# A change to a kernel

A Trainium2 kernel in raw Bass. Each change is traced through the code before it is run; then its result is given, and at the end why.

## The inputs

From the reference program:

~~~python
D_MODEL = 2048
BATCH = 1
SEQ = 512
DEPTH = 1
CHUNK = 64
Q_BLOCK = 128
EPS = 1e-6
ATT_HEADS = 8
ATT_KV_HEADS = 2
HEAD_DIM = 128
ATT_WIDTH = ATT_HEADS * HEAD_DIM
KV_WIDTH = ATT_KV_HEADS * HEAD_DIM
IDX_HEADS = 16
IDX_DIM = 64
INDEX_TOPK = 256
ROPE_THETA = 500000.0
ROPE_FRACTION = 4
SSM_GROUP_CH = 16
SSM_GROUPS = 32
SSM_WIDTH = SSM_GROUPS * SSM_GROUP_CH
SSM_STATE = 64
DT_MIN = 0.001
DT_MAX = 0.1
N_BRANCH = 2
SPLITS = (ATT_WIDTH, KV_WIDTH, KV_WIDTH, ATT_WIDTH,
          IDX_HEADS * IDX_DIM, IDX_DIM, IDX_HEADS,
          SSM_WIDTH, SSM_WIDTH,
          N_BRANCH * D_MODEL)
IN_WIDTH = sum(SPLITS)
kernel_name = "hybrid_dsa_s5_gated_merge"
_drawn_inputs = setup_inputs
def setup_inputs(seed: int = 0) -> dict:
    key = jax.random.key(seed)
    ks = jax.random.split(key, 20)
    f32 = jnp.float32
    def nrm(k, shape, scale):
        return jax.random.normal(k, shape, f32) * scale
    x = jax.random.normal(ks[0], (BATCH, SEQ, D_MODEL), f32)
    offset = jax.random.randint(ks[1], (BATCH, 1), 0, 4096, dtype=jnp.int32)
    positions = offset + jnp.arange(SEQ, dtype=jnp.int32)[None, :]
    g_norm = 1.0 + nrm(ks[2], (DEPTH, D_MODEL), 0.01)
    w_in = nrm(ks[3], (DEPTH, D_MODEL, IN_WIDTH), D_MODEL ** -0.5)
    b_merge = nrm(ks[4], (DEPTH, N_BRANCH * D_MODEL), 0.01)
    a_re = -0.5 + nrm(ks[5], (DEPTH, SSM_GROUPS, SSM_STATE), 0.01)
    a_im = (math.pi * jnp.arange(SSM_STATE, dtype=f32))[None, None, :] + nrm(ks[6], (DEPTH, SSM_GROUPS, SSM_STATE), 0.01)
    log_dt = jax.random.uniform(ks[7], (DEPTH, SSM_GROUPS), f32, math.log(DT_MIN), math.log(DT_MAX))
    ssm_b_re = nrm(ks[8], (DEPTH, SSM_GROUPS, SSM_STATE, SSM_GROUP_CH), (2 * SSM_GROUP_CH) ** -0.5)
    ssm_b_im = nrm(ks[9], (DEPTH, SSM_GROUPS, SSM_STATE, SSM_GROUP_CH), (2 * SSM_GROUP_CH) ** -0.5)
    ssm_c_re = nrm(ks[10], (DEPTH, SSM_GROUPS, SSM_GROUP_CH, SSM_STATE), SSM_STATE ** -0.5)
    ssm_c_im = nrm(ks[11], (DEPTH, SSM_GROUPS, SSM_GROUP_CH, SSM_STATE), SSM_STATE ** -0.5)
    ssm_d = nrm(ks[12], (DEPTH, SSM_GROUPS, SSM_GROUP_CH), 1.0)
    w_glu = nrm(ks[13], (DEPTH, SSM_WIDTH, SSM_WIDTH), SSM_WIDTH ** -0.5)
    b_glu = nrm(ks[14], (DEPTH, SSM_WIDTH), 0.01)
    w_att_out = nrm(ks[15], (DEPTH, ATT_WIDTH, D_MODEL), ATT_WIDTH ** -0.5)
    w_ssm_out = nrm(ks[16], (DEPTH, SSM_WIDTH, D_MODEL), SSM_WIDTH ** -0.5)
    w_out = nrm(ks[17], (DEPTH, D_MODEL, D_MODEL), D_MODEL ** -0.5)
    g_final = 1.0 + nrm(ks[18], (D_MODEL,), 0.01)
    return {"x": x, "positions": positions, "g_norm": g_norm, "w_in": w_in, "b_merge": b_merge,
            "a_re": a_re, "a_im": a_im, "log_dt": log_dt, "ssm_b_re": ssm_b_re, "ssm_b_im": ssm_b_im,
            "ssm_c_re": ssm_c_re, "ssm_c_im": ssm_c_im, "ssm_d": ssm_d, "w_glu": w_glu, "b_glu": b_glu,
            "w_att_out": w_att_out, "w_ssm_out": w_ssm_out, "w_out": w_out, "g_final": g_final}
def setup_inputs(seed=0):
    import zlib
    import numpy as np
    out = dict(_drawn_inputs(seed))
    spreads = {}
    factors = {'g_norm': 8.0,
     'b_merge': 42.529,
     'a_re': 64.0,
     'a_im': 48.168,
     'log_dt': 49.48,
     'ssm_b_re': 64.0,
     'ssm_b_im': 64.0,
     'ssm_c_re': 64.0,
     'ssm_c_im': 64.0,
     'b_glu': 64.0,
     'g_final': 32.297}
    for name, (base, spread) in spreads.items():
        noise = np.random.default_rng([zlib.crc32(name.encode()), seed]).standard_normal(out[name].shape)
        drawn = base * np.exp(spread * noise) if base else spread * noise
        out[name] = __import__('jax').numpy.asarray(drawn.astype(out[name].dtype))
    for name, factor in factors.items():
        out[name] = (out[name] * factor).astype(out[name].dtype)
    return out
~~~

## The kernel

This version passes the check below. Parts that the changes do not touch are left out, as marked.

~~~python
from contextlib import ExitStack
import concourse.bass as bass
import numpy as np
from concourse import mybir
F32 = mybir.dt.float32
F32R = mybir.dt.float32r
I32 = mybir.dt.int32
ALU = mybir.AluOpType
ACT = mybir.ActivationFunctionType
AX_X = mybir.AxisListType.X
P = 128
SEQ = 512
D = 2048
TOK = SEQ // P
KD = D // P
# ... lines 16 to 18 left out
IDX_HEADS, IDX_DIM, TOPK, CHUNK = 16, 64, 128, 64
THETA = 500000.0
GROUPS, GCH, STATE = 32, 16, 64
SSM_W = GROUPS * GCH
PAIRS = GROUPS // 2
QUADS = PAIRS // 4
WIDTHS = (ATT_W, KV_W, KV_W, ATT_W, IDX_HEADS * IDX_DIM, IDX_DIM, IDX_HEADS, SSM_W, SSM_W, 2 * D)
COL_Q, COL_K, COL_V, COL_AG, COL_QI, COL_KI, COL_WI, COL_U, COL_SG, COL_MERGE = (
# ... lines 27 to 32 stand in the diff
ROUND = 1.5 * 2.0 ** 23
# ... lines 34 to 36 left out
SEGMENTS = [("kidx", 1, 1), ("qidx", 8, 1), ("k", 2, 1), ("v", 2, 1), ("q", 8, 1), ("attgate", 8, 1), ("u", 4, 1),
            ("attout", 8, 2), ("merge0", 16, 1), ("ssmgate", 4, 1), ("glu", 1, 4), ("merge1_first", 2, 1),
            ("ssmout", 4, 4), ("merge1", 14, 1), ("out", 16, 1)]
EARLY = 2
PER_UNIT = {name: k for name, _, k in SEGMENTS}
UNIT0, TILE0 = {}, {}
_u = _t = 0
for _name, _n, _k in SEGMENTS:
    UNIT0[_name], TILE0[_name] = _u, _t
    _u, _t = _u + _n, _t + _n * _k
ITEMS_PER_UNIT = 4
ATT_STEPS = {("attgate", 6): range(0, 5), ("attgate", 7): range(5, 10),
# ... lines 49 to 51 left out
    for _ in range(3):
# ... lines 53 to 60 left out
    half = HD // 8
# ... lines 62 to 64 left out
    half = IDX_DIM // 8
# ... lines 66 to 71 left out
    parity = (row[:, None] // GCH) % 2 == (row[None, :] // STATE)
    return {"c_cols": freq, "c_ident": np.eye(P, dtype=np.float32), "c_parity": parity.astype(np.float32)}
def hybrid_kernel(nc, x, positions, g_norm, w_in, b_merge, a_re, a_im, log_dt, b_re, b_im, c_re, c_im, d_skip,
                  w_glu, b_glu, w_att_out, w_ssm_out, w_out, g_final, c_cols, c_ident, c_parity, out):
    w_in_v = w_in[0].rearrange("(k p) n -> p k n", p=P)
    w_att_v = w_att_out[0].rearrange("(k p) n -> p k n", p=P)
    w_ssm_v = w_ssm_out[0].rearrange("(k p) n -> p k n", p=P)
    w_glu_v = w_glu[0].rearrange("(k p) n -> p k n", p=P)
    w_out_v = w_out[0].rearrange("(k p) n -> p k n", p=P)
    x_v = x[0].rearrange("(t p) d -> t p d", p=P)
    out_v = out[0].rearrange("(t p) d -> t p d", p=P)
    with ExitStack() as ctx:
        base = -(-nc.sbuf_base // 32) * 32
        cursor = [base]
        def region(size):
            at = cursor[0]
            cursor[0] += size
            return at
        def at(name, offset, shape, dt=F32):
            return nc.alloc_sbuf_tensor_at(name, [P] + shape, dt, offset=offset)
# ... lines 92 to 100 stand in the diff
        g_cols = at("g_cols", region(160), [40])
        small = at("small", region(KB), [256])
        par = at("par", region(18 * 64), [18, PAIRS])
# ... lines 104 to 106 left out
        def take(name, shape, dt=F32):
            size = int(np.prod(shape)) * 4
            here = o[0]
# ... lines 110 to 127 left out
        ya = at("ya", r1, [KD, SEQ])
# ... lines 129 to 145 left out
        parity = take("parity", [P])
# ... lines 147 to 178 left out
        gate = at("gate", r4, [2, SEQ])
# ... lines 180 to 183 left out
        banks = [ctx.enter_context(nc.psum_tensor(f"bank{i}", [P, 512], F32)) for i in range(8)]
# ... lines 185 to 193 stand in the diff
        rstd_ready = sem("rstd_ready")
        rms_done, h_turned, h_high, h_low = (sem(n) for n in ("rms_done", "h_turned", "h_high", "h_low"))
        h_ready = sem("h_ready")
        v_step, a_step = sem("v_step"), sem("a_step")
        ang_ready, table_done = sem("ang_ready"), sem("table_done")
        kidx_ready = sem("kidx_ready")
# ... lines 200 to 209 left out
        gate_ready, gate_used = sem("gate_ready"), sem("gate_used")
        s_ready, g_ready, m_high, m_low = sem("s_ready"), sem("g_ready"), sem("m_high"), sem("m_low")
# ... lines 212 to 218 left out
        def tiles_through(u):
            for name, n, k in reversed(SEGMENTS):
                if u >= UNIT0[name]:
                    return TILE0[name] + (u - UNIT0[name] + 1) * k
            return 0
        def q_parts(h):
            i = h // 2
# ... lines 226 to 252 stand in the diff
            for t in range(1, TOK):
                sp.dma_start(xt[:, t, :], x_v[t]).then_inc(x_loaded[t], 16)
            n0 = IDX_DIM + IDX_HEADS
            sp.dma_start(w_raw[:, 0, 0:KD * n0].rearrange("p (k n) -> p k n", k=KD),
# ... lines 257 to 293 stand in the diff
                        sp.dma_start(res[:, t, :], x_v[t]).then_inc(res_loaded, 16)
                    sp.wait_ge(m_low, KD)
                    sp.dma_start(g_last[:, :], g_final.rearrange("(a d) -> a d", a=1).to_broadcast([P, D])
                                 ).then_inc(gf_loaded, 16)
            for t in range(TOK):
                sp.wait_ge(final_done, t + 1)
                sp.dma_start(out_v[t][:, 0:V_COLS], res[:, t, 0:V_COLS]).then_inc(stored, 16)
                sp.wait_ge(final_rest_done, t + 1)
                sp.dma_start(out_v[t][:, V_COLS:D], res[:, t, V_COLS:D]).then_inc(stored, 16)
            sp.wait_ge(stored, 2 * 16 * TOK)
        @block.gpsimd
        def _(pool):
            pool.wait_ge(g_loaded, 16)
# ... lines 307 to 343 stand in the diff
                if t:
                    pool.wait_ge(final_rest_done, t)
                pool.tensor_tensor(rest[:, :], res[:, t, V_COLS:D], g_last[:, V_COLS:D], ALU.mult).then_inc(rest_ready, 1)
        @block.tensor
        def _(pe):
# ... lines 349 to 365 left out
            h_hi = [act_hi[:, k, :] for k in range(KD)]
            h_lo = [act_lo[:, k, :] for k in range(KD)]
# ... lines 368 to 379 stand in the diff
                        out_ap = stream_bank[parity][:, 0:x_hi[0].shape[-1]]
                        product(out_ap, terms, x_hi, x_lo, between).then_inc(tile_done, 1)
                return body
# ... lines 383 to 395 left out
            pe.wait_ge(split_done, 1)
            width = IDX_DIM + IDX_HEADS
            product_high_first(stream_bank[0][0:width, :],
                               [(w_hi[:, 0, k * width:(k + 1) * width], w_lo[:, 0, k * width:(k + 1) * width], k)
                                for k in range(KD)], h_hi, h_lo).then_inc(tile_done, 1)
# ... lines 401 to 417 stand in the diff
                if n == 0:
# ... lines 419 to 429 left out
            for name, count in (("k", 2), ("v", 2), ("q", 8)):
# ... lines 431 to 437 stand in the diff
                        pe.wait_ge(wv_ready, 1)
                        pe.wait_ge(tile_free, TILE0["v"] + KV_HEADS)
# ... lines 440 to 445 left out
            def attention_step(s):
# ... lines 447 to 465 left out
                if s >= 3:
# ... lines 467 to 471 left out
                    for k in range(b + 1):
                        last = nc.tensor.matmul(sum_bank[i % 2][:, 0:P], v_tok[:, k, (h // 4) * HD:(h // 4 + 1) * HD],
# ... lines 474 to 493 stand in the diff
                    nc.tensor.transpose(pair_bank[r][:, q * P:(q + 1) * P],
                                        b_blk[:, r, q, :, :, :].rearrange("p a b c -> p (a b c)"), ident[:, :])
# ... lines 496 to 502 stand in the diff
                if q >= 2 and jj == 0:
# ... lines 504 to 522 left out
            for n in range(PAIRS + QUADS):
                name, i = ("merge0", n) if n < PAIRS else ("ssmgate", n - PAIRS)
                if 1 <= n <= PAIRS:
# ... lines 526 to 540 stand in the diff
                    pe.wait_ge(split_done, u + 1)
# ... lines 542 to 544 left out
                    steps = [(k, t, n) for k in ks for t in (1, 2, 3, 0) for n in range(2)]
                    if c == 7:
                        steps = [(k, t, n) for t in range(TOK) for n in range(2) for k in ks]
                    for k, t, n in steps:
                        if half == 0 and (k, t, n) == (0, 0, 0):
                            pe.wait_ge(tile_free, TILE0["out"])
                        if half == 1 and k == 0:
                            pe.wait_ge(bank_taken, 2 * t + n + 1)
# ... lines 553 to 559 stand in the diff
                        last = nc.tensor.matmul(out_ap, ml, w_hi[:, slot, w], start=False, stop=(k == KD - 1))
                        if k == KD - 1 and (t, n) != (TOK - 1, 1):
                            last.then_inc(bank_done, 1)
                    last.then_inc(tile_done, 1)
        @block.scalar
        def _(act):
            count = [0]
            def link(ins):
# ... lines 568 to 573 stand in the diff
# ... lines 574 to 581 left out
            for t in range(TOK):
                if t + 1 < TOK:
                    rms_of(t + 1)
                for kq in range(4):
                    n = 4 * t + kq
# ... lines 587 to 592 stand in the diff
                                 ACT.Copy).then_inc(tile_free, 1)
            for w in range(2):
# ... lines 595 to 597 left out
# ... lines 598 to 603 stand in the diff
            for i in range(1, 8):
# ... lines 605 to 610 stand in the diff
                    act.dma_start(par[rows, 0, :], a_re[0].rearrange("(j g) p -> g p j", g=2)[g]).then_inc(par_loaded, 16)
                    act.dma_start(par[rows, 1, :], a_im[0].rearrange("(j g) p -> g p j", g=2)[g]).then_inc(par_loaded, 16)
                    act.dma_start(par[rows, 2, :], log_dt.rearrange("o (j g) -> g o j", g=2)[g].to_broadcast([STATE, PAIRS])
# ... lines 614 to 620 stand in the diff
                        act.wait_ge(acc_done, n - 1)
                    nc.scalar.activation(relu[:, n % 2, 0:(b + 1) * P], pair_bank[n % 2][:, 0:(b + 1) * P], ACT.Relu,
                                         scale=IDX_DIM ** -0.5).then_inc(relu_done, 1)
# ... lines 624 to 633 left out
            def attention_step(s):
# ... lines 635 to 641 left out
                if 2 <= s < len(items) + 2:
# ... lines 643 to 647 left out
# ... lines 648 to 657 stand in the diff
# ... lines 658 to 661 left out
# ... lines 662 to 673 stand in the diff
            for r, src in enumerate((b_re, b_im)):
# ... lines 675 to 681 left out
            act.dma_start(parity[:, :], c_parity).then_inc(bc_loaded, 16)
# ... lines 683 to 688 stand in the diff
                    nc.scalar.activation(c_w[:, 1, :, :].rearrange("p q n -> p (q n)"), turn_bank[1][:, :], ACT.Copy, scale=-1.0
# ... lines 690 to 701 left out
            act.wait_ge(tile_done, TILE0["merge0"])
            u_high_part(0)
# ... lines 704 to 709 stand in the diff
                    act.wait_ge(ssm_loaded, 3 * 16)
                act.wait_ge(tile_done, t + 1)
                nc.scalar.activation(gate[:, j % 2, :], stream_bank[t % 2][:, :], ACT.Sigmoid, bias=g_cols[:, j:j + 1]
                                     ).then_inc(tile_free, 1)
# ... lines 714 to 716 left out
                if j + 1 < PAIRS:
# ... lines 718 to 729 stand in the diff
            def merge1_gate(j):
                act.wait_ge(gate_used, KD + j - 1)
                t = merge1_tile(j)
                copy_tile(t, gate[:, j % 2, :], stream_bank[t % 2][:, :], ACT.Sigmoid, bias=g_cols[:, 16 + j:17 + j])
# ... lines 734 to 751 stand in the diff
                nc.scalar.activation(res[:, t, V_COLS:D], rest[:, :], ACT.Copy, scale=small[:, 188 + t:189 + t]
# ... lines 753 to 758 stand in the diff
                        col = 160 + 4 * t + 2 * half + c
                        lo = half * 1024 + c * 512
                        link(nc.scalar.activation(ya[:, 0, :], res[:, t, lo:lo + 512], ACT.Square, accum_out=small[:, col:col + 1]))
# ... lines 762 to 770 left out
        def _(dve):
            v = nc.vector
            count = [0]
            def link(ins):
# ... lines 775 to 780 stand in the diff
# ... lines 781 to 816 left out
# ... lines 817 to 824 stand in the diff
# ... lines 825 to 827 left out
# ... lines 828 to 833 stand in the diff
            dve.wait_ge(table_done, 2)
            link(rotate(k_raw[0:IDX_DIM, :], rot_idx, idx_partner, IDX_DIM))
# ... lines 836 to 840 left out
            for i in range(8):
# ... lines 842 to 847 stand in the diff
                    link(v.tensor_copy(q_parts(h)[high], raw[high]))
                    last = v.tensor_tensor(q_parts(h)[low], raw[high], q_parts(h)[high].bitcast(F32), ALU.subtract)
# ... lines 850 to 874 left out
            for b in range(1, TOK):
                for h in range(IDX_HEADS):
# ... lines 877 to 879 left out
# ... lines 880 to 885 stand in the diff
                            buf = kT[:, unit, :] if unit < 2 else qT[:, unit - 4, :]
                            rotate(buf, rot_head, head_partner).then_inc(qk_ready, 1)
                            dve.wait_ge(qk_ready, unit + 1 if unit < 2 else unit - 1)
# ... lines 889 to 896 stand in the diff
# ... lines 897 to 905 left out
# ... lines 906 to 911 stand in the diff
# ... lines 912 to 925 left out
            for (c_, s_), (c2, s2) in zip(rotors, rotors[1:]):
                tt(p_(T1), c_, c_, ALU.mult)
# ... lines 928 to 933 stand in the diff
# ... lines 934 to 949 left out
                if s >= 3:
# ... lines 951 to 953 left out
                    if b == 0:
# ... lines 955 to 963 stand in the diff
            t_b = b_blk[:, 0, :, :, 0:1, :].rearrange("p q a b c -> p (q a b) c")
            for r, op in ((0, ALU.subtract), (1, ALU.add)):
# ... lines 966 to 968 left out
            for r in range(2):
# ... lines 970 to 978 stand in the diff
# ... lines 979 to 1009 left out
# ... lines 1010 to 1015 stand in the diff
                                b_hi[:, r, :, :].rearrange("p q n -> p (q n)").bitcast(F32), ALU.subtract).then_inc(b_split, 1)
# ... lines 1017 to 1023 left out
            for j in range(PAIRS):
# ... lines 1025 to 1028 left out
                v.tensor_tensor(p0, br, er, ALU.mult)
# ... lines 1030 to 1035 stand in the diff
                    u_low_part((j + 1) // 4)
# ... lines 1037 to 1060 left out
                    e_double(j + 1, 8)
# ... lines 1062 to 1067 stand in the diff
                v.tensor_tensor(s_lo[:, k, :], uT[:, k, :], s_hi[:, k, :].bitcast(F32), ALU.subtract).then_inc(ready, 1)
# ... lines 1069 to 1080 stand in the diff
                dve.wait_ge(m_high, k + 1)
                v.tensor_tensor(m_lo[:, k, :], ya[:, k, :], m_hi[:, k, :].bitcast(F32), ALU.subtract).then_inc(m_low, 1)
            for j in range(KD):
                dve.wait_ge(tile_free, TILE0["ssmout"] + j + 1 if j < EARLY else merge1_tile(j) + 1)
                g_ = gate[:, j % 2, :]
                link(v.tensor_tensor(g_, g_, yb[:, j, :], ALU.mult))
# ... lines 1087 to 1092 stand in the diff
                dve.wait_ge(squares_done, t + 1)
                v.reciprocal(small[:, 188 + t:189 + t], small[:, 184 + t:185 + t]).then_inc(scale_ready, 1)
                dve.wait_ge(scale_ready, t + 1)
                v.scalar_tensor_tensor(res[:, t, 0:V_COLS], res[:, t, 0:V_COLS], small[:, 188 + t:189 + t], g_last[:, 0:V_COLS],
                                       ALU.mult, ALU.mult).then_inc(final_done, 1)
# ... lines 1098 to 1103 stand in the diff
                            dve.wait_ge(tile_done, TILE0["out"] + 8 * half + 8)
# ... lines 1105 to 1126 left out
~~~

## The check

Each version is built for the chip and then run in the instruction-level simulator with its race detector on. The run must end, and the outputs must be finite and agree with the reference within bounds. A version can fail by a data race, a semaphore race, a deadlock, NaN or inf, wrong values, a read of memory that it has not written, or a refusal by the build. The simulator fills memory that was never written with NaN and refuses most reads of bytes that still belong to an earlier tile. The race detector takes semaphore waits and drains, with what follows from them, as order. Queue order serves between TensorE's matmuls and transposes, except in the row-tile case below; on another engine it does not order a compute instruction's write after an earlier compute instruction's read, whatever the distance. It also counts as data races, when nothing orders them, two engines on one PSUM bank and 32-partition quadrant, reads included; two matmuls from different row tiles of one tiling mode into one bank and quadrant; and two Pool instructions in which different Q7 cores both read or both write the same 16 partitions, the cores being counted from each operand's start partition. A wait on an engine's compute instruction covers its earlier compute instructions. Most reads of SBUF or PSUM bytes last written under another tensor's name are refused, padding included.

## Change 1, to the kernel above

~~~diff
--- before.py
+++ after.py
@@ -27,6 +27,7 @@
     int(c) for c in np.cumsum((0,) + WIDTHS[:-1]))
 V_COLS = 1344
 UNIT = 2048
+SLOTS = 3
 REPLACED = -3.4e38
 MASKED = -3.0e38
 TOOK_BELOW = -3.2e38
@@ -92,9 +93,10 @@
         KB = 1024
         act_hi = at("act_hi", region(32 * KB), [KD, SEQ], F32R)
         act_lo = at("act_lo", region(32 * KB), [KD, SEQ], F32R)
-        w_raw = at("w_raw", region(16 * KB), [2, UNIT])
-        w_hi = at("w_hi", region(16 * KB), [2, UNIT], F32R)
-        w_lo = at("w_lo", region(16 * KB), [2, UNIT], F32R)
+        w_at = region(8 * KB * SLOTS)
+        w_raw = at("w_raw", w_at, [SLOTS, UNIT])
+        w_lo = at("w_lo", w_at, [SLOTS, UNIT], F32R)
+        w_hi = at("w_hi", region(8 * KB * SLOTS), [SLOTS, UNIT], F32R)
         uT = at("uT", region(8 * KB), [QUADS, SEQ])
         ident = at("ident", region(KB // 2), [P])
         cols = at("cols", region(32), [6])
@@ -185,9 +187,8 @@
         stream_bank, pair_bank, turn_bank, sum_bank = banks[0:2], banks[2:4], banks[4:6], banks[6:8]
         def sem(name):
             return ctx.enter_context(nc.semaphore(name))
-        raw_loaded = [sem("raw_loaded0"), sem("raw_loaded1")]
+        raw_loaded = [sem(f"raw_loaded{i}") for i in range(SLOTS)]
         high_done, split_done = sem("high_done"), sem("split_done")
-        slot_claimed = sem("slot_claimed")
         tile_done, tile_free = sem("tile_done"), sem("tile_free")
         x_loaded = [sem(f"x_loaded{t}") for t in range(TOK)]
         ident_loaded, consts_loaded, g_loaded, ssm_loaded = (sem(n) for n in ("ident_loaded", "consts_loaded", "g_loaded", "ssm_loaded"))
@@ -226,27 +227,20 @@
             return q_even[:, i, :] if h % 2 == 0 else q_odd_a[:, i, :] if i < 2 else q_odd_b[:, i - 2, :]
         def merge1_tile(j):
             return TILE0["merge1_first"] + j if j < EARLY else TILE0["merge1"] + j - EARLY
-        def unit_loop(eng, name, body):
+        def units(name):
             n = dict((s, c) for s, c, _ in SEGMENTS)[name]
-            u0 = UNIT0[name]
-            if n < 4:
-                for i in range(n):
-                    body(u0 + i, (u0 + i) % 2, i)
-                return
-            with eng.Fori(0, n // 2) as i:
-                for half in range(2):
-                    body(u0 + half + 2 * i, (u0 + half) % 2, 2 * i + half)
+            return range(UNIT0[name], UNIT0[name] + n)
+        LAST_UNIT = UNIT0["out"] + 16
         @block.sync
         def _(sp):
             def raw(slot, k):
                 return w_raw[:, slot, :].rearrange("p (k n) -> p k n", k=k)
-            def loads(name, source, k):
-                def body(u, slot, i):
-                    sp.wait_ge(split_done, u - 1)
-                    sp.dma_start(raw(slot, k), source(i)).then_inc(raw_loaded[slot], 16)
-                unit_loop(sp, name, body)
+            def load(u, k, source):
+                if u >= SLOTS:
+                    sp.wait_ge(tile_done, tiles_through(u - SLOTS))
+                sp.dma_start(raw(u % SLOTS, k), source).then_inc(raw_loaded[u % SLOTS], 16)
             def w_in_cols(col):
-                return lambda i: w_in_v[:, :, bass.ds(col + P * i, P)]
+                return w_in_v[:, :, col:col + P]
             sp.dma_start(xt[:, 0, :], x_v[0]).then_inc(x_loaded[0], 16)
             sp.dma_start(ident[:, :], c_ident).then_inc(ident_loaded, 16)
             sp.dma_start(g_row[:, :], g_norm.to_broadcast([P, D])).then_inc(g_loaded, 16)
@@ -257,37 +251,30 @@
                          w_in_v[:, :, COL_KI:COL_KI + n0]).then_inc(raw_loaded[0], 16)
             for dst, src in ((cols[:, :], c_cols), (pos_i[:, :], positions.to_broadcast([P, SEQ]))):
                 sp.dma_start(dst, src).then_inc(consts_loaded, 16)
-            sp.dma_start(raw(1, KD), w_in_v[:, :, COL_QI:COL_QI + P]).then_inc(raw_loaded[1], 16)
-            sp.wait_ge(split_done, 1)
-            sp.dma_start(raw(0, KD), w_in_v[:, :, COL_QI + P:COL_QI + 2 * P]).then_inc(raw_loaded[0], 16)
-            with sp.Fori(1, 4) as i:
-                for half in range(2):
-                    sp.wait_ge(split_done, 2 * i + half)
-                    sp.dma_start(raw((1 + half) % 2, KD), w_in_v[:, :, bass.ds(2 * P * i + (COL_QI + half * P), P)]
-                                 ).then_inc(raw_loaded[(1 + half) % 2], 16)
+            for i, u in enumerate(units("qidx")):
+                load(u, KD, w_in_cols(COL_QI + P * i))
             with nc.allow_non_contiguous_dma(reason="one column per feature tile"):
                 sp.dma_start(g_cols[:, 0:32], b_merge[0].rearrange("(c p) -> p c", p=P)).then_inc(ssm_loaded, 16)
                 sp.dma_start(g_cols[:, 32:36], b_glu[0].rearrange("(c p) -> p c", p=P)).then_inc(ssm_loaded, 16)
                 sp.dma_start(g_cols[:, 36:40], d_skip[0].rearrange("(q g) c -> (g c) q", q=QUADS)).then_inc(ssm_loaded, 16)
-            loads("k", w_in_cols(COL_K), KD)
-            loads("v", w_in_cols(COL_V), KD)
-            loads("q", w_in_cols(COL_Q), KD)
-            loads("attgate", w_in_cols(COL_AG), KD)
-            loads("u", w_in_cols(COL_U), KD)
-            loads("attout", lambda i: w_att_v[:, :, bass.ds(2 * P * i, 2 * P)], 8)
-            loads("merge0", w_in_cols(COL_MERGE), KD)
-            loads("ssmgate", w_in_cols(COL_SG), KD)
-            loads("glu", lambda i: w_glu_v, 4)
-            loads("merge1_first", w_in_cols(COL_MERGE + D), KD)
-            loads("ssmout", lambda i: w_ssm_v[:, :, bass.ds(SSM_W * i, SSM_W)], 4)
-            loads("merge1", w_in_cols(COL_MERGE + D + EARLY * P), KD)
+            for name, col in (("k", COL_K), ("v", COL_V), ("q", COL_Q), ("attgate", COL_AG), ("u", COL_U)):
+                for i, u in enumerate(units(name)):
+                    load(u, KD, w_in_cols(col + P * i))
+            for i, u in enumerate(units("attout")):
+                load(u, 8, w_att_v[:, :, 2 * P * i:2 * P * (i + 1)])
+            for name, col in (("merge0", COL_MERGE), ("ssmgate", COL_SG)):
+                for i, u in enumerate(units(name)):
+                    load(u, KD, w_in_cols(col + P * i))
+            load(UNIT0["glu"], 4, w_glu_v)
+            for i, u in enumerate(units("merge1_first")):
+                load(u, KD, w_in_cols(COL_MERGE + D + P * i))
+            for i, u in enumerate(units("ssmout")):
+                load(u, 4, w_ssm_v[:, :, SSM_W * i:SSM_W * (i + 1)])
+            for i, u in enumerate(units("merge1")):
+                load(u, KD, w_in_cols(COL_MERGE + D + EARLY * P + P * i))
             for half in range(2):
-                with sp.Fori(0, 4) as i:
-                    for p in range(2):
-                        slot = (UNIT0["out"] + p) % 2
-                        sp.wait_ge(split_done, 2 * i + (UNIT0["out"] + 8 * half + p - 1))
-                        sp.dma_start(raw(slot, 2), w_out_v[:, bass.ds(4 * i + 2 * p, 2), half * 1024:half * 1024 + 1024]
-                                     ).then_inc(raw_loaded[slot], 16)
+                for c in range(8):
+                    load(UNIT0["out"] + 8 * half + c, 2, w_out_v[:, 2 * c:2 * c + 2, half * 1024:half * 1024 + 1024])
                 if half == 0:
                     sp.wait_ge(gate_used, 2 * KD)
                     for t in range(TOK):
@@ -307,37 +294,9 @@
             for i, t in enumerate((1, 2)):
                 pool.wait_ge(x_loaded[t], 16)
                 pool.tensor_tensor(xg[:, i, :], xt[:, t, :], g_row[:, :], ALU.mult).then_inc(xg_ready, 1)
-            def split(slot, u, n_el=UNIT):
-                pool.tensor_scalar(w_hi[:, slot, 0:n_el], w_raw[:, slot, 0:n_el], 1.0, 1.0, ALU.mult, ALU.mult
-                                   ).then_inc(high_done, 1)
-                pool.wait_ge(high_done, u + 1)
-                pool.tensor_tensor(w_lo[:, slot, 0:n_el], w_raw[:, slot, 0:n_el], w_hi[:, slot, 0:n_el].bitcast(F32),
-                                   ALU.subtract).then_inc(split_done, 1)
-            def gate_y_a(j, slot):
-                pool.wait_ge(tile_free, j + (TILE0["merge0"] + 1))
-                if not isinstance(j, int):
-                    pool.sem_inc(slot_claimed, 1)
-                here = ya[:, bass.ds(j, 1), :].rearrange("p a n -> p (a n)")
-                pool.tensor_tensor(here, here, gate[:, slot, :], ALU.mult).then_inc(gate_used, 1)
-            for name, n, k in SEGMENTS:
-                u0 = UNIT0[name]
-                for u in range(u0, u0 + (n if n < 4 else 2)):
-                    pool.wait_ge(raw_loaded[u % 2], 16 * (u // 2 + 1))
-                    if u >= 2:
-                        pool.wait_ge(tile_done, tiles_through(u - 2))
-                    split(u % 2, u, KD * (IDX_DIM + IDX_HEADS) if name == "kidx" else UNIT)
-                    if name == "ssmgate":
-                        gate_y_a(KD - 2 + u - u0, (u - u0) % 2)
-                if n >= 4:
-                    with pool.Fori(1, n // 2) as i:
-                        for half in range(2):
-                            slot = (u0 + half) % 2
-                            pool.wait_ge(raw_loaded[slot], 16 * i + 16 * ((u0 + half) // 2 + 1))
-                            pool.wait_ge(tile_done, 2 * k * i + (TILE0[name] + (half - 1) * k))
-                            pool.sem_inc(slot_claimed, 1)
-                            split(slot, 2 * i + (u0 + half))
-                            if name == "merge0":
-                                gate_y_a(2 * i + (half - 2), half)
+            for j in range(KD):
+                pool.wait_ge(tile_free, TILE0["merge0"] + j + 1)
+                pool.tensor_tensor(ya[:, j, :], ya[:, j, :], gate[:, j % 2, :], ALU.mult).then_inc(gate_used, 1)
             pool.wait_ge(gf_loaded, 16)
             for t in range(TOK):
                 pool.wait_ge(bank_taken, 8 + 2 * t + 2)
@@ -368,12 +327,13 @@
             def project(name, x_hi, x_lo, k_n):
                 per = dict((s, c) for s, _, c in SEGMENTS)[name]
                 n_el = per * P
-                def body(u, slot, i, between=None):
+                def body(u, i, between=None):
+                    slot = u % SLOTS
                     pe.wait_ge(split_done, u + 1)
                     for m in range(per):
                         t = (i * per) + (TILE0[name] + m)
-                        parity = (TILE0[name] + (per * ((slot - UNIT0[name]) % 2)) + m) % 2
-                        if not (isinstance(t, int) and t < 2):
+                        parity = t % 2
+                        if t >= 2:
                             pe.wait_ge(tile_free, t - 1)
                         terms = [(w_hi[:, slot, k * n_el + m * P:k * n_el + (m + 1) * P],
                                   w_lo[:, slot, k * n_el + m * P:k * n_el + (m + 1) * P], k) for k in range(k_n)]
@@ -401,17 +361,15 @@
             late_hi = [act_hi[:, k, P:SEQ] for k in range(KD)]
             late_lo = [act_lo[:, k, P:SEQ] for k in range(KD)]
             qi = project("qidx", late_hi, late_lo, KD)
-            qi(1, 1, 0)
+            qi(1, 0)
             pe.wait_ge(tile_free, 1)
             for t in range(TOK):
                 last = nc.tensor.transpose(turn_bank[0][:, IDX_HEADS * t:IDX_HEADS * (t + 1)],
                                            w_idxT[IDX_DIM:IDX_DIM + IDX_HEADS, t * P:(t + 1) * P],
                                            ident[IDX_DIM:IDX_DIM + IDX_HEADS, IDX_DIM:IDX_DIM + IDX_HEADS])
             last.then_inc(wv_turned, 1)
-            qi(2, 0, 1)
-            with pe.Fori(1, 4) as i:
-                qi(2 * i + 1, 1, 2 * i)
-                qi(2 * i + 2, 0, 2 * i + 1)
+            for i in range(1, 8):
+                qi(1 + i, i)
             idx_items = [(b, h) for b in range(1, TOK) for h in range(IDX_HEADS)]
             def indexer_item(n):
                 b, h = idx_items[n]
@@ -431,7 +389,7 @@
                 unit = project(name, h_hi, h_lo, KD)
                 for i in range(count):
                     first = ITEMS_PER_UNIT * done
-                    unit(UNIT0[name] + i, (UNIT0[name] + i) % 2, i,
+                    unit(UNIT0[name] + i, i,
                          lambda k: indexer_item(first + k // 4) if k % 4 == 2 else None)
                     done += 1
                     if (name, i) == ("q", 0):
@@ -474,20 +432,18 @@
                                                 pT[:, i % 2, k * P:(k + 1) * P], start=(k == 0), stop=(k == b))
                     last.then_inc(pv_done, 1)
             attgate = project("attgate", h_hi, h_lo, KD)
-            with pe.Fori(0, 3) as i:
-                for half in range(2):
-                    attgate(2 * i + (UNIT0["attgate"] + half), (UNIT0["attgate"] + half) % 2, 2 * i + half)
+            for i in range(6):
+                attgate(UNIT0["attgate"] + i, i)
             for name, i in (("attgate", 6), ("attgate", 7), ("u", 0), ("u", 1), ("u", 2), ("u", 3)):
                 steps = ATT_STEPS.get((name, i), range(0))
                 behind = {(KD - 1) * (n + 1) // len(steps) - 1: s for n, s in enumerate(steps)}
-                project(name, h_hi, h_lo, KD)(UNIT0[name] + i, (UNIT0[name] + i) % 2, i,
+                project(name, h_hi, h_lo, KD)(UNIT0[name] + i, i,
                                               lambda k: attention_step(behind[k]) if k in behind else None)
             pe.wait_ge(a_low, HEADS)
             attout = project("attout", [a_hi[:, k, :] for k in range(8)], [a_lo[:, k, :] for k in range(8)], 8)
             u0 = UNIT0["attout"]
-            with pe.Fori(0, 3) as i:
-                for half in range(2):
-                    attout(2 * i + (u0 + half), (u0 + half) % 2, 2 * i + half)
+            for i in range(6):
+                attout(u0 + i, i)
             pe.wait_ge(ssm_w_ready, 1)
             for r in range(2):
                 for q in range(QUADS):
@@ -496,7 +452,7 @@
                     last = nc.tensor.transpose(turn_bank[r][:, q * P:(q + 1) * P], c_nat[:, r, q, :], ident[:, :])
             last.then_inc(ssm_w_turned, 1)
             for i in (6, 7):
-                attout(u0 + i, (u0 + i) % 2, i)
+                attout(u0 + i, i)
             def y_of(j):
                 q, jj = j // 4, j % 4
                 pe.wait_ge(x_ready, j + 1)
@@ -526,15 +482,17 @@
                     bu_of(n - 1)
                 if n == 2:
                     pe.wait_ge(c_w_done, 1)
-                project(name, h_hi, h_lo, KD)(UNIT0[name] + i, (UNIT0[name] + i) % 2, i,
+                project(name, h_hi, h_lo, KD)(UNIT0[name] + i, i,
                                               lambda k: y_of(n - 2) if k == KD // 2 and 2 <= n <= PAIRS + 1 else None)
             sh, sl = [s_hi[:, k, :] for k in range(4)], [s_lo[:, k, :] for k in range(4)]
             pe.wait_ge(s_ready, 4)
-            unit_loop(pe, "glu", project("glu", sh, sl, 4))
-            unit_loop(pe, "merge1_first", project("merge1_first", h_hi, h_lo, KD))
-            pe.wait_ge(g_ready, 4)
-            unit_loop(pe, "ssmout", project("ssmout", sh, sl, 4))
-            unit_loop(pe, "merge1", project("merge1", h_hi, h_lo, KD))
+            for name, hi, lo, k_n in (("glu", sh, sl, 4), ("merge1_first", h_hi, h_lo, KD), ("ssmout", sh, sl, 4),
+                                      ("merge1", h_hi, h_lo, KD)):
+                if name == "ssmout":
+                    pe.wait_ge(g_ready, 4)
+                unit = project(name, hi, lo, k_n)
+                for i, u in enumerate(units(name)):
+                    unit(u, i)
             for half in range(2):
                 for c in range(8):
                     u = UNIT0["out"] + 8 * half + c
@@ -553,7 +511,7 @@
                         out_ap = banks[2 * t + n][:, :]
                         m_hi, m_lo = (s_hi, s_lo) if k < QUADS else (act_hi, act_lo)
                         mh, ml = m_hi[:, k, t * P:(t + 1) * P], m_lo[:, k, t * P:(t + 1) * P]
-                        slot = u % 2
+                        slot = u % SLOTS
                         w = slice(k % 2 * 1024 + n * 512, k % 2 * 1024 + n * 512 + 512)
                         nc.tensor.matmul(out_ap, mh, w_hi[:, slot, w], start=(k == 0), stop=False)
                         nc.tensor.matmul(out_ap, mh, w_lo[:, slot, w], start=False, stop=False)
@@ -568,6 +526,13 @@
                 count[0] += 1
                 ins.then_inc(a_step, 1)
                 act.wait_ge(a_step, count[0])
+            highs = [0]
+            def high_through(u_last):
+                for u in range(highs[0], min(u_last + 1, LAST_UNIT)):
+                    n_el = KD * (IDX_DIM + IDX_HEADS) if u == 0 else UNIT
+                    act.wait_ge(raw_loaded[u % SLOTS], 16 * (u // SLOTS + 1))
+                    nc.scalar.activation(w_hi[:, u % SLOTS, 0:n_el], w_raw[:, u % SLOTS, 0:n_el], ACT.Copy).then_inc(high_done, 1)
+                highs[0] = max(highs[0], u_last + 1)
             def copy_tile(t, dst, src, func=ACT.Copy, **kw):
                 act.wait_ge(tile_done, t + 1)
                 nc.scalar.activation(dst, src, func, **kw).then_inc(tile_free, 1)
@@ -587,6 +552,8 @@
                     act.wait_ge(h_turned, n + 1)
                     nc.scalar.activation(act_hi[:, 4 * kq:4 * kq + 4, t * P:(t + 1) * P],
                                          banks[n % 8][:, :].rearrange("p (k n) -> p k n", k=4), ACT.Copy).then_inc(h_high, 1)
+                if t >= 1:
+                    high_through(t - 1)
             act.wait_ge(tile_done, 1)
             nc.scalar.activation(k_raw[0:IDX_DIM, :], stream_bank[0][0:IDX_DIM, :], ACT.Copy).then_inc(kidx_raw, 1)
             nc.scalar.activation(w_idxT[IDX_DIM:IDX_DIM + IDX_HEADS, :], stream_bank[0][IDX_DIM:IDX_DIM + IDX_HEADS, :],
@@ -598,6 +565,7 @@
                 nc.scalar.activation(table[:, 0, :], ang[:, 1, :], ACT.Sin, scale=-1.0, bias=small[:, 251:252]).then_inc(table_done, 1)
             act.wait_ge(table_done, 4)
             copy_tile(1, q_raw[:, 0, 0:SEQ - P], stream_bank[1][:, 0:SEQ - P])
+            high_through(3)
             act.wait_ge(wv_turned, 1)
             nc.scalar.activation(w_idx[:, :, :].rearrange("p t h -> p (t h)"), turn_bank[0][:, 0:TOK * IDX_HEADS], ACT.Copy,
                                  scale=IDX_HEADS ** -0.5).then_inc(wv_ready, 1)
@@ -605,6 +573,7 @@
                 if i >= 2:
                     act.wait_ge(qidx_ready, i - 1)
                 copy_tile(1 + i, q_raw[:, i % 2, 0:SEQ - P], stream_bank[(1 + i) % 2][:, 0:SEQ - P])
+                high_through(3 + i)
             with nc.allow_non_contiguous_dma(reason="one column per pair of groups"):
                 for g in range(2):
                     rows = slice(STATE * g, STATE * g + STATE)
@@ -614,7 +583,9 @@
                                   ).then_inc(par_loaded, 16)
             n = 0
             for dst in [kT[:, i, :] for i in range(2)] + [vT[:, i, :] for i in range(2)] + [qT[:, i, :] for i in range(8)]:
-                for _ in range(ITEMS_PER_UNIT):
+                for item in range(ITEMS_PER_UNIT):
+                    if item == 3:
+                        high_through(UNIT0["k"] + n // ITEMS_PER_UNIT + 2)
                     b = 1 + n // IDX_HEADS
                     act.wait_ge(logit_done, n + 1)
                     if n >= 2:
@@ -648,10 +619,14 @@
                     nc.scalar.activation(pT[:, i % 2, 0:(b + 1) * P], turn_bank[i % 2][:, 0:(b + 1) * P], ACT.Copy
                                          ).then_inc(pT_ready, 1)
             for i in range(HEADS):
-                for s in ATT_STEPS.get(("attgate", i), ()):
+                steps = ATT_STEPS.get(("attgate", i), ())
+                for s in steps:
                     attention_step(s)
+                    if s == steps[3 * len(steps) // 4]:
+                        high_through(UNIT0["attgate"] + i + 2)
                 t = TILE0["attgate"] + i
                 copy_tile(t, gate_a[:, i, :], stream_bank[t % 2][:, :], ACT.Silu)
+                high_through(UNIT0["attgate"] + i + 2)
                 if i == 2:
                     act.wait_ge(par_loaded, 6 * 16)
                     nc.scalar.activation(par[:, 3, :], par[:, 2, :], ACT.Exp).then_inc(par_done, 1)
@@ -662,12 +637,16 @@
                     nc.scalar.activation(par[:, 11, :], par[:, 10, :], ACT.Sin, scale=-1.0, bias=small[:, 251:252]
                                          ).then_inc(par_done, 1)
             for i in range(QUADS):
-                for s in ATT_STEPS.get(("u", i), ()):
+                steps = ATT_STEPS.get(("u", i), ())
+                for s in steps:
                     attention_step(s)
+                    if s == steps[3 * len(steps) // 4]:
+                        high_through(UNIT0["u"] + i + 2)
                 if i == QUADS - 1:
                     for h in range(HEADS):
                         act.wait_ge(att_ready, 24 + h + 1)
                         nc.scalar.activation(a_hi[:, h, :], gate_a[:, h, :], ACT.Copy).then_inc(a_high, 1)
+                    high_through(UNIT0["u"] + i + 2)
                 t = TILE0["u"] + i
                 copy_tile(t, uT[:, i, :], stream_bank[t % 2][:, :])
             act.wait_ge(a_low, HEADS)
@@ -683,6 +662,8 @@
             for i in range(16):
                 t = TILE0["attout"] + i
                 copy_tile(t, ya[:, i, :], stream_bank[t % 2][:, :])
+                if i % 2 == 0:
+                    high_through(UNIT0["attout"] + i // 2 + 2)
                 if i == 11:
                     act.wait_ge(ssm_w_turned, 1)
                     nc.scalar.activation(c_w[:, 0, :, :].rearrange("p q n -> p (q n)"), turn_bank[0][:, :], ACT.Copy)
@@ -704,6 +685,7 @@
             e_scale(0)
             for j in range(KD):
                 t = TILE0["merge0"] + j
+                high_through(UNIT0["merge0"] + j + 2)
                 if j >= 2:
                     act.wait_ge(gate_used, j - 1)
                 if j == 0:
@@ -718,12 +700,14 @@
                     e_scale(j + 1)
                 if j >= 6 and (j - 6) % 4 == 0:
                     gelu((j - 6) // 4)
+            high_through(UNIT0["ssmgate"] + 2)
             act.wait_ge(x_ready, PAIRS)
             for i in range(QUADS):
                 t = TILE0["ssmgate"] + i
                 copy_tile(t, gate_s[:, i, :], stream_bank[t % 2][:, :], ACT.Silu)
                 if i == 1:
                     gelu(QUADS - 1)
+                high_through(UNIT0["ssmgate"] + i + 2)
             for i in range(4):
                 t = TILE0["glu"] + i
                 copy_tile(t, gate_glu[:, i, :], stream_bank[t % 2][:, :], ACT.Sigmoid, bias=g_cols[:, 32 + i:33 + i])
@@ -734,18 +718,24 @@
             def high_of_merge(k):
                 act.wait_ge(gate_used, KD + k + 1)
                 nc.scalar.activation((s_hi if k < QUADS else act_hi)[:, k, :], ya[:, k, :], ACT.Copy).then_inc(m_high, 1)
+            high_through(UNIT0["glu"] + 2)
             for j in range(EARLY):
                 merge1_gate(j)
+                high_through(UNIT0["merge1_first"] + j + 2)
             for i in range(KD):
                 t = TILE0["ssmout"] + i
                 copy_tile(t, yb[:, i, :], stream_bank[t % 2][:, :])
+                if i % 4 == 2:
+                    high_through(UNIT0["ssmout"] + i // 4 + 2)
             for j in range(EARLY, KD):
                 merge1_gate(j)
+                high_through(UNIT0["merge1"] + j - EARLY + 2)
                 if 8 <= j < 8 + QUADS:
                     high_of_merge(j - 8)
             act.wait_ge(tile_done, TILE0["out"])
             for k in range(QUADS, KD):
                 high_of_merge(k)
+            high_through(UNIT0["out"] + 9)
             def scale_rest(t):
                 act.wait_ge(rest_ready, t + 1)
                 act.wait_ge(scale_ready, t + 1)
@@ -753,6 +743,7 @@
                                      ).then_inc(final_rest_done, 1)
             n = 0
             for half in range(2):
+                high_through(LAST_UNIT - 1 if half == 1 else UNIT0["out"] + 9)
                 for t in range(TOK):
                     for c in range(2):
                         act.wait_ge(bank_taken, n + 1)
@@ -775,6 +766,14 @@
                 count[0] += 1
                 ins.then_inc(v_step, 1)
                 dve.wait_ge(v_step, count[0])
+            lows = [0]
+            def low_through(u_last):
+                for u in range(lows[0], min(u_last + 1, LAST_UNIT)):
+                    n_el = KD * (IDX_DIM + IDX_HEADS) if u == 0 else UNIT
+                    dve.wait_ge(high_done, u + 1)
+                    v.tensor_tensor(w_lo[:, u % SLOTS, 0:n_el], w_raw[:, u % SLOTS, 0:n_el],
+                                    w_hi[:, u % SLOTS, 0:n_el].bitcast(F32), ALU.subtract).then_inc(split_done, 1)
+                lows[0] = max(lows[0], u_last + 1)
             def rounded(out_ap, in_ap, factor):
                 link(v.tensor_scalar(out_ap, in_ap, factor, ROUND, ALU.mult, ALU.add))
                 link(v.tensor_scalar(out_ap, out_ap, ROUND, None, ALU.subtract))
@@ -817,8 +816,10 @@
             low_of_h(1)
             norm(2)
             norm(3)
+            low_through(0)
             low_of_h(2)
             low_of_h(3)
+            low_through(1)
             dve.wait_ge(consts_loaded, 32)
             link(v.tensor_copy(pos_f[:, :], pos_i[:, :]))
             for w in range(2):
@@ -828,6 +829,8 @@
                 reduce_angle(ang[:, 0, :], tmp[:, :])
                 v.scalar_tensor_tensor(ang[:, 1, :], ang[:, 0, :], -1.0, ang[:, 0, :], ALU.mult, ALU.max).then_inc(ang_ready, 1)
                 dve.wait_ge(ang_ready, w + 1)
+                if w == 0:
+                    low_through(2)
             idx_partner = [q + 8 if q < 8 else q - 8 if q < 16 else q for q in range(32)]
             head_partner = [(q + 16) % 32 for q in range(32)]
             dve.wait_ge(kidx_raw, 1)
@@ -842,6 +845,7 @@
                 dve.wait_ge(tile_free, TILE0["qidx"] + i + 1)
                 raw = q_raw[:, i % 2, 0:SEQ - P]
                 link(rotate(raw, rot_idx, idx_partner, P, P))
+                low_through(UNIT0["qidx"] + i + 2)
                 for h in (2 * i, 2 * i + 1):
                     high = slice(IDX_DIM * (h % 2), IDX_DIM * (h % 2) + IDX_DIM)
                     low = slice(IDX_DIM - high.start, P - high.start)
@@ -880,6 +884,7 @@
                     n += 1
                     if n % ITEMS_PER_UNIT == 0:
                         unit = n // ITEMS_PER_UNIT - 1
+                        low_through(UNIT0["k"] + unit + 2)
                         t = TILE0["k"] + unit
                         if unit < 2 or unit >= 4:
                             dve.wait_ge(tile_free, t + 1)
@@ -889,8 +894,10 @@
                 if b > 1:
                     close_topk(b - 1)
                 open_topk(b)
-            for _ in range(TOPK // 8):
+            for n in range(TOPK // 8):
                 topk_round(TOK - 1)
+                if n in (4, 11):
+                    low_through(UNIT0["attgate"] + 2 + n // 8)
             close_topk(TOK - 1)
             link(v.memset(bias0[:, :], 0.0))
             link(v.memset(bias0[0:CHUNK, CHUNK:P], MASKED))
@@ -906,6 +913,7 @@
             tt(p_(TH), p_(AI), p_(DT), ALU.mult)
             reduce_angle(p_(TH), p_(KT))
             v.scalar_tensor_tensor(p_(ATH), p_(TH), -1.0, p_(TH), ALU.mult, ALU.max).then_inc(par_go, 1)
+            low_through(UNIT0["attgate"] + 4)
             dve.wait_ge(par_done, 4)
             tt(p_(LBR), p_(MAG), p_(COS), ALU.mult)
             tt(p_(LBI), p_(MAG), p_(SIN), ALU.mult)
@@ -928,6 +936,8 @@
                 tt(p_(T2), s_, s_, ALU.mult)
                 tt(c2, p_(T1), p_(T2), ALU.subtract)
                 link(v.scalar_tensor_tensor(s2, c_, 2.0, s_, ALU.mult, ALU.mult))
+            low_through(UNIT0["attgate"] + 6)
+            low_after = {1: 28, 4: 29, 9: 30, 17: 31, 25: 32, 34: 33}
             items = [(b, h) for b in range(TOK) for h in range(HEADS)]
             for s in range(len(items) + 3):
                 if s < len(items):
@@ -955,9 +965,12 @@
                         dve.wait_ge(tile_free, TILE0["attgate"] + h + 1)
                     ga = gate_a[:, h, b * P:(b + 1) * P]
                     v.tensor_tensor(ga, sum_bank[i % 2][:, 0:P], ga, ALU.mult).then_inc(att_ready, 1)
+                if s in low_after:
+                    low_through(low_after[s])
             for h in range(HEADS):
                 dve.wait_ge(a_high, h + 1)
                 v.tensor_tensor(a_lo[:, h, :], gate_a[:, h, :], a_hi[:, h, :].bitcast(F32), ALU.subtract).then_inc(a_low, 1)
+            low_through(UNIT0["u"] + 5)
             def spread(col, n_):
                 return col.unsqueeze(2).to_broadcast([P, PAIRS, n_])
             dve.wait_ge(bc_loaded, 9 * 16)
@@ -970,9 +983,11 @@
                 for g in range(2):
                     dst = b_blk[:, r, :, :, g:g + 1, :].rearrange("p q a b c -> p (q a b) c")
                     link(v.tensor_scalar(dst, b_bar[:, r, :, :], cols[:, 4 + g:5 + g], None, ALU.mult))
+            low_through(UNIT0["attout"] + 2)
             par_b = parity[:, :].unsqueeze(1).to_broadcast([P, QUADS, P])
             link(v.tensor_tensor(c_nat[:, 0, :, :], c_nat[:, 0, :, :], par_b, ALU.mult))
             v.tensor_tensor(c_nat[:, 1, :, :], c_nat[:, 1, :, :], par_b, ALU.mult).then_inc(ssm_w_ready, 1)
+            low_through(UNIT0["attout"] + 7)
             dve.wait_ge(ssm_w_turned, 1)
             for r in range(2):
                 link(v.tensor_copy(b_hi[:, r, :, :].rearrange("p q n -> p (q n)"), pair_bank[r][:, :]))
@@ -1010,6 +1025,7 @@
             def u_low_part(q):
                 dve.wait_ge(u_high, q + 1)
                 v.tensor_tensor(u_lo[:, :], uT[:, q, :], u_hi[:, :].bitcast(F32), ALU.subtract).then_inc(u_low, 1)
+            low_through(UNIT0["merge0"] + 1)
             dve.wait_ge(tile_done, TILE0["merge0"])
             for r in range(2):
                 v.tensor_tensor(b_lo[r][:, :, :].rearrange("p q n -> p (q n)"), pair_bank[r][:, :],
@@ -1030,6 +1046,7 @@
                 v.tensor_tensor(p1, bi, ei, ALU.mult)
                 v.tensor_tensor(p2, bi, er, ALU.mult)
                 v.tensor_tensor(p3, br, ei, ALU.mult).then_inc(bu_used, 1)
+                low_through(UNIT0["merge0"] + j + 2)
                 if nxt:
                     e_start(j + 1)
                 if nxt and j % 4 == 3:
@@ -1062,6 +1079,7 @@
                 if j >= 5 and j % 4 == 1:
                     y_of_quad(j // 4 - 1)
                 dve.wait_ge(x_ready, j + 1)
+            low_through(UNIT0["ssmgate"] + 2)
             y_of_quad(QUADS - 1)
             def split_s(k, ready):
                 link(v.tensor_copy(s_hi[:, k, :], uT[:, k, :]))
@@ -1069,12 +1087,17 @@
             for k in range(QUADS):
                 dve.wait_ge(gelu_done, k + 1)
                 split_s(k, s_ready)
+            low_through(UNIT0["ssmgate"] + 3)
             for n_, seg, gate_ in ((0, "ssmgate", gate_s), (1, "glu", gate_glu)):
                 for k in range(QUADS):
                     dve.wait_ge(tile_free, TILE0[seg] + k + 1)
                     link(v.tensor_tensor(uT[:, k, :], uT[:, k, :], gate_[:, k, :], ALU.mult))
+                    if seg == "ssmgate" and k >= 2:
+                        low_through(UNIT0["glu"] + k - 2)
+            low_through(UNIT0["merge1_first"] + 1)
             for k in range(QUADS):
                 split_s(k, g_ready)
+            low_through(UNIT0["ssmout"] + 1)
             dve.wait_ge(gate_used, KD)
             def low_of_merge(k):
                 m_hi, m_lo = (s_hi, s_lo) if k < QUADS else (act_hi, act_lo)
@@ -1087,6 +1110,7 @@
                 v.tensor_tensor(ya[:, j, :], ya[:, j, :], g_, ALU.add).then_inc(gate_used, 1)
                 if 9 <= j < 9 + QUADS:
                     low_of_merge(j - 9)
+                low_through(UNIT0["merge1"] + 1 if j == EARLY - 1 else UNIT0["merge1"] + j - EARLY + 2 if j >= EARLY else 0)
             for k in range(QUADS, KD):
                 low_of_merge(k)
             def finish(t):
@@ -1098,6 +1122,7 @@
             dve.wait_ge(res_loaded, 16 * TOK)
             dve.wait_ge(gf_loaded, 16)
             for half in range(2):
+                low_through(LAST_UNIT - 1 if half == 1 else UNIT0["out"] + 9)
                 for t in range(TOK):
                     for n in range(2):
                         if (t, n) == (TOK - 1, 1):
~~~

### Trace

1. Hunks in order.
   - `SLOTS = 3`. `w_raw` and `w_lo` share one address, and `w_hi` has its own.
   - `raw_loaded` becomes three semaphores. `slot_claimed` goes.
   - `unit_loop` goes; `units` and `LAST_UNIT` come.
   - SP loads become `load(u, ...)`, gated on `tile_done`.
   - Pool loses the weight splits and keeps `gate_y_a` as a plain loop.
   - PE loops are unrolled, with `slot = u % SLOTS`.
   - ACT gains `high_through` (writes `w_hi`, increments `high_done`), placed throughout.
   - DVE gains `low_through` (writes `w_lo`, increments `split_done`), placed throughout.

2. Space. Before: 3 x 16 KB = 48 KB. After: 24 KB shared plus 24 KB `w_hi` = 48 KB. The sum is unchanged, so later regions stay where they were.

3. Do the two names on one address break the name rule? Order within a slot: the DMA writes `w_raw`, ACT reads `w_raw`, DVE reads `w_raw` and writes the same elements as `w_lo`, PE reads `w_lo`. The next load writes `w_raw` again before anyone reads under that name. Unit 0 uses 1280 elements in the load, the high and the low alike. Every read matches the last writer's name.

4. Are slot reuses ordered? `load(u)` waits `tile_done` for unit u-3. PE reached that tile after `split_done`, which followed `high_done`, which followed `raw_loaded`. ACT writes `w_hi` of u only after `raw_loaded`, hence after PE's last read of the slot. DVE overwrites `w_raw` only after `high_done >= u + 1`, so ACT's read is over. For unit 3, `tiles_through(0)` = 1 and ACT waits `raw_loaded[0] >= 32`; unit 0's 16 increments had arrived earlier, so two loads never share the count in flight. The split carries no unordered pair.

5. Unit numbers: kidx 0, qidx 1-8, k 9-10, v 11-12, q 13-20, attgate 21-28, u 29-32, attout 33-40, merge0 41-56, ssmgate 57-60, glu 61, merge1_first 62-63, ssmout 64-67, merge1 68-81, out 82-97. First tiles: attout 33, merge0 49, ssmgate 65, glu 69, merge1_first 73, ssmout 75, merge1 91, out 105.

6. In-order queues now carry the splits, so can they wait in a circle?
   - Start: ACT makes highs 0, 1, 2 after t = 1, 2, 3. DVE takes low 0 after `norm(3)`, low 1 after `low_of_h(3)`, low 2 after the first angle. Each high comes earlier without needing that low.
   - qidx trip i: ACT makes high 3+i after tile 1+i, DVE makes low 3+i. PE's unit 1+i had its low two trips before.
   - k/v/q unit m: high 11+m comes at item 3 and needs only unit 8+m done. This chain moves.

7. Attention part. DVE's low 25 stands before `par_done >= 4`. ACT's parameter functions stand under the printed `if i == 2:`; trips up to i = 4 need only tile 25 and would be served. In the steps, high 29 follows ACT step 3 (for `range(0, 5)`, index 3) and low 29 ends DVE s = 4. High 30 follows step 8 and low 30 ends s = 9. The ranges for u are left out, and the printed numbers leave no visible cycle.

8. attout: DVE increments `ssm_w_ready` before `low_through(40)`. High 40 comes at i = 10 on tile 43, which is unit 38, issued before PE's `ssm_w_ready` wait. merge0 trip j: ACT's high 43+j needs unit 40+j, and DVE's low 43+j precedes `e_start(j + 1)`. At j = 0, 7 and 15 these are 43, 50 and 58. Both advance.

9. ssmgate to merge1: low 60 follows `gelu_done`; ACT does `gelu(3)` and then high 60 at i = 1. Low 69 at j = 1 needs high 69 at ssmout i = 14; lows 66 and 67 are made on the way as their highs arrive. At j = 15 the DVE argument is 68 + 15 - 2 + 2 = 83. After this loop units 82 and 83 are split, so `split_done` stands at 84.

10. The out segment. Who makes low 84, and when? DVE's next calls are `low_of_merge(k)`, then `dve.wait_ge(res_loaded, 16 * TOK)` and `dve.wait_ge(gf_loaded, 16)`. Only after them comes `low_through(LAST_UNIT - 1 if half == 1 else UNIT0["out"] + 9)`. Low 84 therefore stands behind both waits.

11. Who raises `res_loaded`? SP does, in `if half == 0:`, after its loop of eight `load(UNIT0["out"] + 8 * half + c, ...)` calls, units 82 to 89. By `if u >= SLOTS: sp.wait_ge(tile_done, tiles_through(u - SLOTS))`:
    - load 84 waits unit 81, tile_done 105: met.
    - load 85 waits unit 82, 106: PE has low 82, so met once the merge lows exist.
    - load 86 waits unit 83, 107: met.
    - load 87 waits unit 84, 108.

12. PE on unit 84 begins with `pe.wait_ge(split_done, u + 1)`, that is 85. The count is 84 and only DVE raises it. DVE waits `res_loaded`, whose DMAs are queued on SP behind load 87. SP waits `tile_done` 108 from PE. The cycle is SP, PE, DVE, SP.

13. Could something else open it? Pool no longer increments `split_done`. ACT reaches high 84 to 86 and then blocks in `high_through(91)` on unit 87's load, which makes no lows. `res_loaded` has no other printed source; `g_last` with `gf_loaded` also follows in the same SP block. Before the change SP's wait was on Pool's splits, which did not depend on `res_loaded`.

14. Remaining places. `for n in range(TOPK // 8)` reuses `n`, whose unit counting is finished. Pool's `ya` product waits `tile_free` 50 + j, which covers ACT's attout copies and gate write. Neither changes the finding.

15. Ranking: the cycle in steps 10 to 12 holds on every schedule, since all three waits stand in program order on their own queues. No earlier race or bad read appeared. The forecast is that the kernel gets to the third unit of the output projection and stops there.

Verdict before the run: it deadlocks (chance of passing: 3 in 100).

### Result

The version deadlocked.

~~~text
DeadlockException: Deadlock detected!
simulate(): machine quiescent with 12 timeline(s) still parked — deadlock:
  Core 0: SP waits for PE, PE waits for DVE, DVE waits for SP.
  Core 0: SP is stuck at I-306 (DMACopy, kernel.py:241): tile_done (Sem105) is 107 and must be >= 108. PE I-5456 (Matmult, kernel.py:518) would add 1, but comes 48 instructions after I-5408, where PE is stuck; 13 more instructions would add to it.
  Core 0: PE is stuck at I-5408 (EventSemaphore, just before kernel.py:516): split_done (Sem104) is 84 and must be >= 85. DVE I-9437 (TensorTensor, kernel.py:774) would add 1, but comes 1 instruction after I-9436, where DVE is stuck; 13 more instructions would add to it.
  Core 0: DVE is stuck at I-9436 (EventSemaphore, just before kernel.py:774): res_loaded (Sem168) is 0 and must be >= 64. SP I-312 (DMACopy, kernel.py:281) would add 16, but comes 3 instructions after I-306, where SP is stuck; 3 more instructions would add to it.
  Core 0: ACT is stuck at I-7147 (Activa
~~~

## Trying a fix

Steps 10 to 12 name this cycle: SP's `tile_done` 107 below 108 is load 87, PE's `split_done` 84 below 85 is unit 84, and DVE's `res_loaded` 0 below 64 precedes low 84. The lows through 91 must precede that wait. The ACT line is cut.

~~~diff
--- before.py
+++ after.py
@@ -1120,4 +1120,5 @@
                 v.scalar_tensor_tensor(res[:, t, 0:V_COLS], res[:, t, 0:V_COLS], small[:, 188 + t:189 + t], g_last[:, 0:V_COLS],
                                        ALU.mult, ALU.mult).then_inc(final_done, 1)
+            low_through(UNIT0["out"] + 9)
             dve.wait_ge(res_loaded, 16 * TOK)
             dve.wait_ge(gf_loaded, 16)
~~~

DVE can now feed units 84 to 89 without `res`, so SP passes load 89, issues the `res` and `g_last` loads, then loads 90 and 91 behind units 87 and 88. PE needs `bank_taken` only from unit 90. At half 1, eight banks are taken before low 92, and load 97 needs unit 94. The later call with `UNIT0["out"] + 9` does nothing. The remaining risk is a fault in the tail, which the first run never reached, or in left-out lines. Chance of passing: 91 in 100.

The patched version passed the check.

The run confirms that the cycle is gone and the tail passes the check; the version was not run on a chip. The patch cures the fault and keeps the change. "The lows through 91 must precede that wait" is too strong: load 89 waits for unit 86, so lows through 86 suffice. Lows 90 and 91 already stood before DVE's half-0 bank work. Moving both waits below the call inside the `half` loop, for half 0, would also do.

## Why change 1 failed

The deciding rule comes from the code: the only increments that could meet each wait stand behind another blocked wait. In the original kernel Pool made the splits, and for units 84 to 89 it waited for nothing that stood behind the `res` loads, which protected the same DVE wait. A chip would hang as well; the Trainium skill's page on debugging hangs names unsatisfiable semaphore waits as a usual cause.

The trace in hindsight. The forecast was right, and by the real cause. Steps 10 to 12 decided it, and they hold. The tile bases in step 5 recount correctly, with `out` at unit 82 and tile 105. Step 7 rested on left-out lines, namely the step ranges for `u`. The failing run got past that part, so it settles the doubt about a cycle there. The trace named no second fault, and the patched version showed none.

To carry over. When the split of streamed weights moves onto an engine that also waits for other data, list each such wait beside the last unit split before it. Then check whether the increments that satisfy it stand, on their own queue, behind a wait that cannot be met until a later unit is split.
